# A change to a kernel

A Trainium2 kernel in raw Bass. Each change is traced through the code before it is run; then its result is given, and at the end why.

## The inputs

From the reference program:

~~~python
D_MODEL = 1024
BATCH = 1
SEQ = 512
DEPTH = 1
D_MIX = D_MODEL
D_HGRN = D_MIX // 2
HGRN_HEAD_DIM = 128
HGRN_HEADS = D_HGRN // HGRN_HEAD_DIM
HGRN_CHUNK = 64
D_ATTN = D_MIX - D_HGRN
ATTN_HEAD_DIM = 64
ATTN_HEADS = D_ATTN // ATTN_HEAD_DIM
DILATED_PATTERNS = ((128, 1), (512, 4), (2048, 16))
D_IN_PROJ = 4 * D_HGRN + 3 * D_ATTN
N_EXPERTS = 32
TOP_K = 4
D_EXPERT = D_MODEL
SWIGLU_ALPHA = 1.702
SWIGLU_LIMIT = 7.0
MOE_BLOCK = 128
NORM_EPS = 1e-6
kernel_name = 'hymba_hgrn2_dilated_moe_block'
_drawn_inputs = setup_inputs
def setup_inputs(seed: int = 0) -> dict:
    key = jax.random.key(seed)
    ks = jax.random.split(key, 16)
    f32 = jnp.float32
    nrm = lambda k, shape, scale: jax.random.normal(k, shape, f32) * scale
    return {
        'x': jax.random.normal(ks[0], (BATCH, SEQ, D_MODEL), f32),
        'norm1_g': 1.0 + nrm(ks[1], (DEPTH, D_MODEL), 0.02),
        'w_in': nrm(ks[2], (DEPTH, D_MODEL, D_IN_PROJ), D_MODEL ** -0.5),
        'hgrn_lb_logits': nrm(ks[3], (DEPTH + 1, D_HGRN), 0.5),
        'hgrn_norm_g': 1.0 + nrm(ks[4], (DEPTH, D_HGRN), 0.02),
        'attn_norm_g': 1.0 + nrm(ks[5], (DEPTH, D_ATTN), 0.02),
        'w_out': nrm(ks[6], (DEPTH, D_MIX, D_MODEL), D_MIX ** -0.5),
        'norm2_g': 1.0 + nrm(ks[7], (DEPTH, D_MODEL), 0.02),
        'router_w': nrm(ks[8], (DEPTH, D_MODEL, N_EXPERTS), D_MODEL ** -0.5),
        'router_b': nrm(ks[9], (DEPTH, N_EXPERTS), 0.01),
        'w_up': nrm(ks[10], (DEPTH, N_EXPERTS, D_MODEL, 2 * D_EXPERT), D_MODEL ** -0.5),
        'b_up': nrm(ks[11], (DEPTH, N_EXPERTS, 2 * D_EXPERT), 0.01),
        'w_down': nrm(ks[12], (DEPTH, N_EXPERTS, D_EXPERT, D_MODEL), D_EXPERT ** -0.5),
        'b_down': nrm(ks[13], (DEPTH, N_EXPERTS, D_MODEL), 0.01),
        'final_norm_g': 1.0 + nrm(ks[14], (D_MODEL,), 0.02),
    }
def setup_inputs(seed=0):
    import zlib
    import numpy as np
    out = dict(_drawn_inputs(seed))
    spreads = {}
    factors = {'hgrn_norm_g': 3.163, 'b_up': 8.0, 'b_down': 8.0, 'final_norm_g': 2.872}
    for name, (base, spread) in spreads.items():
        noise = np.random.default_rng([zlib.crc32(name.encode()), seed]).standard_normal(out[name].shape)
        drawn = base * np.exp(spread * noise) if base else spread * noise
        out[name] = __import__('jax').numpy.asarray(drawn.astype(out[name].dtype))
    for name, factor in factors.items():
        out[name] = (out[name] * factor).astype(out[name].dtype)
    return out
~~~

## The kernel

This version passes the check below. Parts that the changes do not touch are left out, as marked.

~~~python
import math
from contextlib import ExitStack
import numpy as np
import concourse.bass as bass
from concourse import mybir
F32 = mybir.dt.float32
F32R = mybir.dt.float32r
I32 = mybir.dt.int32
ALU = mybir.AluOpType
ACT = mybir.ActivationFunctionType
AX = mybir.AxisListType
P = 128
SEQ = 512
TT = SEQ // P
D = 1024
DK = D // P
# ... lines 17 to 22 left out
NE = 32
TOPK = 4
# ... lines 25 to 30 left out
MAXX = 16
# ... lines 32 to 34 left out
UPC = DK
DNC = DK // 2
NC = UPC + DNC
def shape_constants():
# ... lines 39 to 43 left out
    cols["before"] = (p < f) * 1.0
    cols["iota"] = np.broadcast_to(f, (P, P)) * 1.0
# ... lines 46 to 54 left out
    cols["chunk_go"] = np.broadcast_to((np.arange(SEQ) % CH != 0)[None, :], (P, SEQ)) * 1.0
    cols["tile_go"] = np.broadcast_to((np.arange(TT * NE) % NE != 0)[None, :], (P, TT * NE)) * 1.0
    cols["tok"] = P * np.arange(TT)[None, :] + p - SEQ
    cols["dump_row"] = np.concatenate([SEQ + p, 0 * p], 1)
    cols["expert_row"] = (p % NE == np.arange(NE + 2)[None, :]) * 1.0
    cols["item"] = np.broadcast_to(np.arange(MAXX)[None, :], (P, MAXX)) * 1.0
    at, where = 0, {}
# ... lines 62 to 65 left out
def hybrid_moe_block(nc, x, norm1_g, w_in, lb_logits, hgrn_g, attn_g, w_out, norm2_g, router_w,
# ... lines 67 to 74 left out
    with ctx:
        sems = {}
        def S(name):
            if name not in sems:
                sems[name] = ctx.enter_context(nc.semaphore(name))
            return sems[name]
        top = [16512]
        def at(name, shape, dt=F32):
            size = int(np.prod(shape[1:])) * 4
            t = nc.alloc_sbuf_tensor_at(name, shape, dt, offset=top[0])
            top[0] += -(-size // 32) * 32
            return t
        CW = max(b for _, b in where.values())
        C = at("shape_consts", [P, CW])
        def cst(name):
            a, b = where[name]
            return C[:, a:b]
        ident, ones = cst("ident"), cst("ones")
# ... lines 93 to 99 stand in the diff
        rb_row = at("rb_row", [1, NE])
        shared = top[0]
        def over(name, shape, offset, dt=F32):
            return nc.alloc_sbuf_tensor_at(name, shape, dt, offset=offset)
        X = at("x_rows", [P, TT, D])
        ht0 = top[0]
        HT = at("h_T", [P, DK, SEQ])
        wb0 = top[0]
        Wb = at("w_buf", [P, 2, DK, 512])
        fk0 = top[0]
# ... lines 110 to 112 left out
        g0 = top[0]
        G = at("gate_T", [P, HH, SEQ])
        v0 = top[0]
# ... lines 116 to 119 left out
        oa0 = top[0]
        OA = at("attn_rows", [P, TT, HALF])
        rw_sb = at("router_w_sb", [P, DK, NE])
        hg0 = top[0]
# ... lines 124 to 138 left out
        HX = over("h_high", [P, DK, SEQ], ht0, F32R)
        HL = over("h_low", [P, DK, SEQ], shared, F32R)
        WPH = over("w_in_high", [P, 4, DK, P], wb0, F32R)
        WPL = over("w_in_low", [P, 4, DK, P], wb0 + 16384, F32R)
        WPR = over("w_in_raw", [P, 2, DK, P], oa0)
        XN = over("x_scaled", [P, TT, D], fk0)
        junk = over("x_sq", [P, D], g0)
        ZR = over("zero_rows", [P, D], hg0)
        E = over("scores", [P, 2, 1280], fk0)
        PTs = over("probs_T", [P, 2, 1280], fk0 + 10240)
        osq = over("attn_sq", [P, TT, DH], fk0 + 20480)
        assert fk0 + 20480 + 1024 <= g0
        H2T = HT[:, 0:HH, :].rearrange("p k s -> p (k s)").rearrange("p (b k m) -> p b k m", b=2, m=P)
        H2 = over("h2_rows", [P, TT, D], v0)
        G2 = over("g2_rows", [P, D], v0 + 16384)
        bias_raw = over("bias_raw", [64, NF + D], v0 + 20480)
        LG = over("router_work", [P, 8, TT * NE], oa0)
        assert v0 + 20480 + 12288 <= oa0 and oa0 + 8192 <= hg0
        top[0] = hg0
        raw = [at(f"w_raw{n}", [P, NF]) for n in range(6)]
        end = max(top[0], hg0 + 46 * 1024 + 512)
        assert end <= nc.sbuf_usable_end, (end, nc.sbuf_usable_end)
        raw += [over(f"w_raw{n}", [P, NF], fk0 + (n - 6) * 8192) for n in range(6, 9)]
        raw += [over(f"w_raw{n}", [P, NF], fk0 + (n - RAW) * 8192) for n in range(9, RAW)]
        assert fk0 + 3 * 8192 <= g0
        wh = over("w_high", [P, SPL, NF], g0, F32R)
        wl = over("w_low", [P, SPL, NF], g0 + SPL * 8192, F32R)
        assert g0 + 2 * SPL * 8192 <= hg0
        top[0] = shared
# ... lines 168 to 173 stand in the diff
        ah = at("a_high", [P, DK, P], F32R)
        al0 = top[0]
        al = at("a_low", [P, DK, P], F32R)
        Y = at("y_rows", [P, D])
        SEL = at("slot_sel", [P, TT, P])
        BSU = at("bias_sel_up", [64, P], F32R)
        BSD = at("bias_sel_down", [64, P], F32R)
        IDXG = at("gather_rows", [P, 1], I32)
# ... lines 182 to 187 stand in the diff
        PS = ctx.enter_context(nc.psum_tensor("psum", [P, 8, 512], F32))
        vec_T = small[:, 0:24]
        g1c, lbc, hgc, agc = small[:, 0:8], small[:, 8:16], small[:, 16:20], small[:, 20:24]
        ss1, r1 = small[:, 24:28], small[:, 28:32]
        lbe = small[:, 32:40]
        lbm, lbz, lb, oml = small[:, 40:44], small[:, 44:48], small[:, 48:52], small[:, 52:56]
        mx, nmx = small[:, 56:64], small[:, 64:72]
        den, rden = small[:, 72:80], small[:, 80:88]
        ss2, r2 = small[:, 88:92], small[:, 92:96]
        ssa, ra = small[:, 96:128], small[:, 128:160]
        dec = small[:, 160:192]
        rtmp = small[:, 192:224]
        top8 = small[:, 224:256].rearrange("p (t n) -> p t n", n=8)
# ... lines 201 to 206 stand in the diff
            jobs += [(g, j) for j in range(4)]
        BETWEEN = ("g", "aq", "ak", "av")
        for h in range(HH):
            g = BETWEEN[h]
# ... lines 211 to 226 left out
        jobs += [("pos",)]
# ... lines 228 to 243 left out
        GROUPS = {"f": 1, "g": 3, "q": 0, "v": 2, "aq": 4, "ak": 5, "av": 6}
        GORDER = ["f", "q", "v", "g", "aq", "ak", "av"]
# ... lines 246 to 253 left out
        Tflat = PS[:, 6:8, :].rearrange("p b f -> p (b f)")
        Uflat = PS[:, 0:4, :].rearrange("p b (f two) -> p (b f) two", two=2)
        Yflat = PS[:, 4:6, :].rearrange("p b f -> p (b f)")
        raw_landed = [S(f"raw_landed{s}") for s in range(RAW)]
# ... lines 258 to 263 stand in the diff
        y_ready = S("y_ready")
        class Chunks:
            def __init__(self, reg, mul, off):
                self.reg, self.mul, self.off = reg, mul, off
# ... lines 268 to 275 left out
        CHUNKS = [("up", c) for c in range(UPC)] + [("down", c) for c in range(DNC)]
        FIRST = Chunks(0, 0, 0)
        SECOND = Chunks(0, 0, UPC)
        END = Chunks(0, 0, UPC + NC * (NE - 1))
        def main_chunks(e):
# ... lines 281 to 294 stand in the diff
            xv = x.rearrange("(t p) d -> p t d", p=P)
            for i in range(TT):
                sp.dma_start(X[:, i, :], xv[:, i, :]).then_inc(S(f"x_in{i}"), 16)
# ... lines 298 to 303 left out
            for c in range(4 * len(GORDER)):
# ... lines 305 to 312 left out
                col = GROUPS[GORDER[c // 4]] * 512 + c % 4 * P
                sp.dma_start(WPR[:, c % 2, :, :], w_in[:, col:col + P].rearrange("(k p) n -> p k n", p=P)
# ... lines 315 to 319 left out
            sp.dma_start(X[:, :, :], xv).then_inc(S("x_again"), 16)
            def load(q, n, m, e):
# ... lines 322 to 324 left out
                if kind == "up":
                    src = w_up[bass.ds(e, 1), c * P:(c + 1) * P, :].rearrange("e p n -> p (e n)")
                    dst = raw[q.slot(m, RAW)][:, :]
                else:
                    src = w_down[bass.ds(e, 1), 2 * c * P:2 * (c + 1) * P, :].rearrange("e (t p) n -> p (e t) n", p=P)
                    dst = raw[q.slot(m, RAW)][:, :].rearrange("p (t n) -> p t n", t=2)
                sp.dma_start(dst, src).then_inc(raw_landed[q.slot(m, RAW)], 16)
            def step(q, e_up, e_down, first=0):
                for n in range(first, NC):
                    e = e_up if n < UPC else e_down
                    if e is not None:
                        load(q, n, n if e_up is not None else n - UPC, e)
            freed(sp, "o", HH - 1)
            for n in range(6):
                load(FIRST, n, n, 0)
# ... lines 340 to 345 left out
            load(FIRST, 6, 6, 0)
            load(FIRST, 7, 7, 0)
            load(SECOND, 0, 0, 1)
            accv = acc_dram[0:SEQ, :].rearrange("(t p) d -> p t d", p=P)
            norv = normed_dram[0:SEQ, :].rearrange("(t p) d -> p t d", p=P)
            for i in range(TT):
                for n in range(2):
                    freed(sp, "x2", i, n)
                sp.dma_start(accv[:, i, :], X[:, i, :]).then_inc(S("rows_out"), 16)
                sp.wait_ge(S("h2_rows"), i + 1)
                sp.dma_start(norv[:, i, :], H2[:, i, :]).then_inc(S("rows_out"), 16)
            for n in range(1, 4):
                load(SECOND, n, n, 1)
            step(SECOND, 1, 0, first=4)
            with sp.Fori(2, NE) as e:
                step(main_chunks(e), e, e - 1)
            step(END, None, NE - 1)
            sp.wait_ge(S("items_ready"), 1)
            nx = sp.value_load(CNT[0:1, 0:1], min_val=0, max_val=MAXX)
            with sp.Fori(0, MAXX) as j:
                with sp.If(nx > j):
                    ex = sp.value_load(CNT[0:1, bass.ds(j + MAXX, 1)], min_val=0, max_val=NE - 1)
                    step(over_chunks(j), ex, ex)
            sp.wait_ge(blocks_added, nx + (NE + 1))
# ... lines 370 to 375 left out
                sp.dma_start(outv[:, i, :], YF[:, i, :]).then_inc(S("stored"), 16)
            sp.wait_ge(S("stored"), 16 * TT)
        @block.gpsimd
# ... lines 379 to 392 stand in the diff
                pool.indirect_dma_start(acc_dram, bass.IndirectOffsetOnAxis(IDXS[:, 0:1], 0), Y[:, :], None,
                                        compute_op=ALU.add).then_inc(acc_added, 16)
                pool.wait_ge(acc_added, (q + 1) * 16)
                pool.sem_inc(blocks_added, 1)
# ... lines 397 to 417 stand in the diff
            b = h % 2
            if h >= 2:
                full(act, "o", h - 2)
# ... lines 421 to 424 left out
            act.activation(KE[:, b, :], DD[:, :], ACT.Exp, scale=-1.0).then_inc(S("exps"), 1)
# ... lines 426 to 429 left out
        def _(act):
            act.wait_ge(S("warm"), 1)
            act.activation(warm[:, 1:2], warm[:, 0:1], ACT.Sqrt).then_inc(S("tables"), 1)
            for i in range(TT):
# ... lines 434 to 436 left out
                act.activation(junk[:, :], X[:, i, :], ACT.Square, accum_out=ss1[:, i:i + 1]).then_inc(S("ss1"), 1)
            act.wait_ge(S("mean_eps"), 1)
            root(act, r1, ss1)
            for i in range(TT // 2):
                act.wait_ge(S("r1"), 1)
                act.activation(XN[:, i, :], X[:, i, :], ACT.Copy, scale=r1[:, i:i + 1]).then_inc(S("xn"), 1)
            def w_high(c):
# ... lines 444 to 446 left out
                act.activation(WPH[:, c % 4, :, :], WPR[:, c % 2, :, :], ACT.Copy).then_inc(S("w_in_high"), 1)
# ... lines 448 to 450 left out
            for k in range(DK):
                full(act, "hT", k)
                act.activation(HX[:, k, :], bank("hT", k), ACT.Copy, scale=g1c[:, k:k + 1]).then_inc(S("h_high"), 1)
# ... lines 454 to 461 left out
            for h in range(HH):
                full(act, "q", h)
                act.activation(Q[:, h, :], bank("q", h), ACT.Copy).then_inc(free_sem("q", h), 1)
# ... lines 465 to 469 left out
            for j in range(4):
                full(act, "v", j)
                act.activation(V[:, j, :], bank("v", j), ACT.Copy).then_inc(free_sem("v", j), 1)
            for c in range(12, 16):
                w_high(c)
            def projected(h, j):
# ... lines 476 to 479 left out
                else:
                    buf = {"aq": AQ, "ak": AK, "av": AV}[g]
                    act.activation(buf[:, j, :], bank(g, j), ACT.Copy).then_inc(free_sem(g, j), 1)
# ... lines 483 to 502 left out
            for h in range(AH):
                for i in range(TT):
                    act.wait_ge(S("neg_max"), TT * h + i + 1)
                    s = E[:, h % 2, EOFF[i]:EOFF[i] + P * (i + 1)]
                    act.activation(s, s, ACT.Exp, bias=nmx[:, TT * (h % 2) + i:TT * (h % 2) + i + 1], scale=DH ** -0.5,
                                   accum_out=den[:, TT * (h % 2) + i:TT * (h % 2) + i + 1]).then_inc(S("probs"), 1)
                for c in range(3):
# ... lines 510 to 515 left out
                    act.activation(PTs[:, h % 2, lo:hi], bank("pt", h, c)[:, 0:hi - lo], ACT.Copy
# ... lines 517 to 519 left out
            for j in range(4):
                full(act, "oT", j)
                act.activation(HT[:, 4 + j, :], bank("oT", j), ACT.Copy, scale=agc[:, j:j + 1]
                               ).then_inc(free_sem("oT", j), 1)
            for i in range(TT + 1):
                if i < TT:
                    for n in range(2):
                        freed(act, "x2", i, n)
                    act.activation(H2[:, i, :], X[:, i, :], ACT.Square, accum_out=ss2[:, i:i + 1]).then_inc(S("ss2"), 1)
                    act.wait_ge(S("mean_eps"), 3 + i)
                    root(act, r2[:, i:i + 1], ss2[:, i:i + 1])
                if i:
# ... lines 532 to 534 left out
                    act.activation(H2T[:, (i - 1) % 2, 4:8, :], bank("h2T", i - 1, 1).rearrange("p (k m) -> p k m", m=P),
                                   ACT.Copy).then_inc(free_sem("h2T", i - 1, 1), 1)
            act.wait_ge(S("lg_shifted"), 1)
            act.activation(LG[:, 1, :], LG[:, 1, :], ACT.Exp).then_inc(S("lg_exp"), 1)
            act.activation(warm[:, 2:3], warm[:, 0:1], ACT.Silu).then_inc(S("tables"), 1)
            def cast(q, n, m):
# ... lines 541 to 543 left out
                act.activation(wh[:, q.slot(m, SPL), :], raw[q.slot(m, RAW)][:, :], ACT.Copy).then_inc(wh_ready, 1)
            def x_high(e, use):
                act.wait_ge(t_full, use + 1)
                act.activation(xh[:, :, :].rearrange("p k m -> p (k m)"), Tflat, ACT.Copy).then_inc(xh_ready, 1)
            def a_high(q, use):
                act.wait_ge(t_full, use + 1)
                act.activation(ah[:, :, :].rearrange("p k m -> p (k m)"), Tflat, ACT.Copy, scale=1.0 / ALPHA
                               ).then_inc(ah_ready, 1)
            def silu(q, up_chunks_end):
                act.wait_ge(chunk_used, up_chunks_end)
                if not isinstance(q, int) or q:
                    act.wait_ge(a_ready, q)
                act.activation(LN[:, :], Uflat[:, :, 1], ACT.Copy, bias=1.0).then_inc(lin_ready, 1)
                act.activation(SG[:, :], Uflat[:, :, 0], ACT.Silu, scale=ALPHA).then_inc(u_free, 1)
# ... lines 558 to 564 stand in the diff
                    if (n < UPC and up) or (n >= UPC and down):
                        cast(q, n, n if up else n - UPC)
                    if n == 1 and y:
                        gated(e - 2, e - 2, q.count(0, 0))
                    if n == 3 and down:
# ... lines 570 to 576 stand in the diff
            x_high(0, X0)
            for n in range(SPL, UPC):
                cast(FIRST, n, n)
            cast(SECOND, 0, 0)
            cast(SECOND, 1, 1)
            act.wait_ge(chunk_used, FIRST.count(UPC - 1, 1))
            x_high(1, X1)
            silu(0, FIRST.count(UPC - 1, 1))
            step(1, SECOND, True, True, False, first=2)
            with act.Fori(2, NE) as e:
                step(e, main_chunks(e), True, True, True)
            gated(NE - 2, NE - 2, END.count(0))
            a_high(NE - 1, use_a(NE - 1))
            for n in range(UPC, NC):
                cast(END, n, n - UPC)
# ... lines 592 to 594 left out
            with act.Fori(0, MAXX) as j:
                with act.If(nx > j):
                    q = over_chunks(j)
                    x_high(j, j * 3 + (OVER + 1))
                    for n in range(UPC):
                        cast(q, n, n)
                    silu(j + NE, q.count(UPC - 1, 1))
                    a_high(j + NE, j * 3 + (OVER + 2))
                    for n in range(UPC, NC):
# ... lines 604 to 611 left out
        def _(dve):
            link_count = [0]
            def link(ins):
                link_count[0] += 1
                ins.then_inc(S("dve_link"), 1)
                dve.wait_ge(S("dve_link"), link_count[0])
            def mean_eps(dst, src, n):
                dve.tensor_scalar(dst, src, 1.0 / n, EPS, ALU.mult, ALU.add).then_inc(S("mean_eps"), 1)
            roots = [0]
            def refined(r, mean, tmp):
# ... lines 622 to 624 left out
                link(dve.tensor_tensor(tmp, r, r, ALU.mult))
                link(dve.scalar_tensor_tensor(tmp, tmp, -0.5, mean, ALU.mult, ALU.mult))
                return dve.scalar_tensor_tensor(r, tmp, 1.5, r, ALU.add, ALU.mult)
            def spread(col, n):
                return col.unsqueeze(2).broadcast_to([P, col.shape[1], n])
# ... lines 630 to 633 left out
            for i in range(TT // 2, TT):
                dve.tensor_scalar(XN[:, i, :], X[:, i, :], r1[:, i:i + 1], None, ALU.mult).then_inc(S("xn_rest"), 1)
# ... lines 636 to 644 left out
            for k in range(DK):
                dve.wait_ge(S("h_high"), k + 1)
                dve.scalar_tensor_tensor(HL[:, k, :], bank("hT", k), g1c[:, k:k + 1], HX[:, k, :].bitcast(F32),
                                         ALU.mult, ALU.subtract).then_inc(free_sem("hT", k), 1)
# ... lines 649 to 658 left out
            for h in range(HH):
                freed(dve, "f", h)
                link(dve.tensor_scalar(F[:, h, :], F[:, h, :], oml[:, h:h + 1], lb[:, h:h + 1], ALU.mult, ALU.add))
                dve.tensor_scalar(K[:, h, :], F[:, h, :], -1.0, 1.0, ALU.mult, ALU.add).then_inc(S("f_ready"), 1)
# ... lines 663 to 684 left out
            def scaled(h):
# ... lines 686 to 689 left out
                for buf, by in ((QE, Q), (KE, K), (KD, K), (QB, Q)):
                    dve.tensor_tensor(buf[:, b, :], buf[:, b, :], by[:, h, :], ALU.mult).then_inc(S("qk_scaled"), 1)
# ... lines 692 to 695 left out
            for h in range(HH):
# ... lines 697 to 735 left out
                dve.tensor_scalar(RM[:, :], bank("ss", h), 1.0 / P, EPS, ALU.mult, ALU.add).then_inc(free_sem("ss", h), 1)
# ... lines 737 to 739 left out
                dve.tensor_tensor(G[:, h, :], bank("o", h), R[:, :], ALU.mult).then_inc(free_sem("o", h), 1)
# ... lines 741 to 764 left out
            for h in range(AH):
# ... lines 766 to 779 left out
                dve.tensor_tensor(OA[:, :, h * DH:(h + 1) * DH], bank("pv", h)[:, 0:TT * DH].rearrange("p (t d) -> p t d", d=DH),
                                  spread(rden[:, b:b + TT], DH), ALU.mult).then_inc(free_sem("pv", h), 1)
# ... lines 782 to 787 left out
            for h in range(AH):
                oh = OA[:, :, h * DH:(h + 1) * DH]
                dve.tensor_tensor(oh, oh, spread(ra[:, TT * h:TT * (h + 1)], DH), ALU.mult).then_inc(S("attn_read"), 1)
# ... lines 791 to 797 left out
            for i in range(TT + 2):
# ... lines 799 to 814 left out
                if i >= 2:
                    full(dve, "lg", i - 2)
                    tile = slice((i - 2) * NE, (i - 1) * NE)
                    dve.tensor_copy(LG[:, 0, tile], bank("lg", i - 2)[:, 0:NE]).then_inc(free_sem("lg", i - 2), 1)
# ... lines 819 to 827 left out
            link(dve.tensor_tensor_scan(LG[:, 4, :], cst("tile_go"), LG[:, 3, :], 0.0, ALU.mult, ALU.add))
            link(dve.tensor_reduce(rt[:, 0, :], lgv(2), AX.X, ALU.add))
            link(dve.tensor_scalar(rt[:, 0, :], rt[:, 0, :], -1.0, float(TOPK), ALU.mult, ALU.add))
            link(dve.tensor_tensor(lgv(4), lgv(4), spread(rt[:, 0, :], NE), ALU.is_le))
            link(dve.tensor_tensor(LG[:, 3, :], LG[:, 3, :], LG[:, 4, :], ALU.mult))
            link(dve.tensor_tensor(LG[:, 2, :], LG[:, 2, :], LG[:, 3, :], ALU.add))
            dve.memset(LG[:, 3, 0:NE], 0.0).then_inc(S("selected"), 1)
            dve.wait_ge(S("selected"), 1)
            dve.wait_ge(S("lg_exp"), 1)
            link(dve.tensor_tensor(LG[:, 1, :], LG[:, 1, :], LG[:, 2, :], ALU.mult))
            link(dve.tensor_reduce(rt[:, 1, :], lgv(1), AX.X, ALU.add))
            link(dve.reciprocal(rt[:, 1, :], rt[:, 1, :]))
            link(dve.memset(pos_t[:, :, :], -1.0))
            link(dve.memset(vals_t[:, :, :, :], 0.0))
            link(dve.tensor_tensor(vals_t[:, :, 0:NE, 1:2].rearrange("p t e o -> p t (e o)"), lgv(1), spread(rt[:, 1, :], NE), ALU.mult))
            full(dve, "pos")
            link(dve.scalar_tensor_tensor(LG[:, 5, :], bank("pos")[:, 0:TT * NE], 1.0, LG[:, 2, :], ALU.add, ALU.mult))
            link(dve.tensor_copy(counts, bank("pos")[:, TT * NE:TT * NE + NE]))
            link(dve.tensor_scalar(pos_t[:, :, 0:NE], lgv(5), -1.0, None, ALU.add))
            link(dve.tensor_scalar(lgv(7), pos_t[:, :, 0:NE], float(P), None, ALU.is_ge))
            link(dve.scalar_tensor_tensor(lgv(7), pos_t[:, :, 0:NE], float(2 * P), lgv(7), ALU.is_ge, ALU.add))
            link(dve.scalar_tensor_tensor(lgv(7), pos_t[:, :, 0:NE], float(3 * P), lgv(7), ALU.is_ge, ALU.add))
            link(dve.scalar_tensor_tensor(lgv(7), lgv(7), -float(P), pos_t[:, :, 0:NE], ALU.mult, ALU.add))
            link(dve.tensor_tensor(vals_t[:, :, 0:NE, 0:1].rearrange("p t e o -> p t (e o)"), spread(cst("tok"), NE), lgv(7), ALU.subtract))
            dve.wait_ge(S("rows_out"), 32 * TT)
            full(dve, "pos")
            dve.tensor_copy(CNT[:, 2:3], bank("pos")[:, 0:1]).then_inc(S("front_done"), 1)
            def overflow_items():
                cnt = counts
                ext, last = small[:, 96:128], small[:, 128:160]
                link(dve.tensor_scalar(ext, cnt, float(P), None, ALU.is_gt))
                link(dve.scalar_tensor_tensor(ext, cnt, float(2 * P), ext, ALU.is_gt, ALU.add))
                link(dve.scalar_tensor_tensor(ext, cnt, float(3 * P), ext, ALU.is_gt, ALU.add))
                link(dve.tensor_tensor_scan(last, ones[:, 0:NE], ext, 0.0, ALU.mult, ALU.add))
                before, ends = items[:, 0, :, :], items[:, 1, :, :]
                lasts = last.unsqueeze(1).broadcast_to([P, MAXX, NE])
                link(dve.tensor_tensor(before, lasts, spread(cst("item"), NE), ALU.is_le))
                link(dve.tensor_reduce(itf[:, :], before, AX.X, ALU.add))
                link(dve.tensor_tensor(ends, before, lasts, ALU.mult))
                link(dve.tensor_reduce(block_off[:, :], ends, AX.X, ALU.max))
                link(dve.scalar_tensor_tensor(block_off[:, :], block_off[:, :], -1.0, cst("item"), ALU.add, ALU.subtract))
                link(dve.tensor_scalar(block_off[:, :], block_off[:, :], float(P), None, ALU.mult))
                link(dve.tensor_copy(CNT[:, MAXX:2 * MAXX], itf[:, :]))
                link(dve.tensor_copy(CNT[:, 0:1], last[:, NE - 1:NE]))
                dve.tensor_copy(CNT[:, 1:2], last[:, NE - 1:NE]).then_inc(S("items_ready"), 1)
            def make_sel(col, offset=None):
                for i in range(TT):
                    p_col = pos_t[:, i, bass.ds(col, 1)]
                    if offset is None:
                        ins = dve.tensor_scalar(SEL[:, i, :], cst("iota"), p_col, None, ALU.is_equal)
# ... lines 878 to 890 stand in the diff
                                  wh[:, q.slot(m, SPL), :].bitcast(F32), ALU.subtract).then_inc(wl_ready, 1)
            def x_low(g, use):
                dve.wait_ge(xh_ready, g + 1)
                dve.tensor_tensor(xl[:, :, :].rearrange("p k m -> p (k m)"), Tflat,
                                  xh[:, :, :].rearrange("p k m -> p (k m)").bitcast(F32), ALU.subtract).then_inc(t_free, 1)
            def a_low(q):
                dve.wait_ge(ah_ready, q + 1)
                dve.scalar_tensor_tensor(al[:, :, :].rearrange("p k m -> p (k m)"), Tflat, 1.0 / ALPHA,
                                         ah[:, :, :].rearrange("p k m -> p (k m)").bitcast(F32), ALU.mult, ALU.subtract
                                         ).then_inc(t_free, 1)
# ... lines 901 to 930 stand in the diff
                        x_low(e + 1, None)
# ... lines 932 to 964 stand in the diff
                    ex = dve.value_load(CNT[0:1, bass.ds(j + MAXX, 1)], min_val=0, max_val=NE - 1)
# ... lines 966 to 972 stand in the diff
                    for n in range(UPC):
                        split(q, n)
                    swiglu(j + NE)
# ... lines 976 to 982 stand in the diff
                mean_eps(ss1[:, i:i + 1], ss1[:, i:i + 1], D)
                link(refined(r1[:, i:i + 1], ss1[:, i:i + 1], rtmp[:, 0:1]))
                dve.scalar_tensor_tensor(YF[:, i, :], XF[:, i, :], r1[:, i:i + 1], GF[:, :], ALU.mult, ALU.mult
                                         ).then_inc(S("out_ready"), 1)
        @block.tensor
        def _(pe):
# ... lines 989 to 1009 left out
            def project(g, j):
                c = 4 * GORDER.index(g) + j
                rows = g in ("v", "av")
                pe.wait_ge(S("w_in_low"), c - j + 4 if rows else c + 1)
                o = begin(g, j)
                for k in range(DK):
                    if c == 0:
                        freed(pe, "hT", k)
                    for h_part, w_part in ((HL, WPH), (HX, WPH), (HX, WPL)):
                        if rows:
                            ins = pe.matmul(blocks_of(o), h_part[:, k, j * P:(j + 1) * P], w_part[:, :, k, :],
                                            start=(k == 0 and h_part is HL), stop=(k == DK - 1 and w_part is WPL))
                        else:
                            ins = pe.matmul(o, w_part[:, j, k, :], h_part[:, k, :],
                                            start=(k == 0 and h_part is HL), stop=(k == DK - 1 and w_part is WPL))
# ... lines 1025 to 1159 left out
            o = begin("pos")
            sel = LG[:, 2, :].rearrange("p (t e) -> p t e", e=NE)
            counts_of = o[:, 0:(TT + 1) * NE].rearrange("p (t e) -> p t e", e=NE)
            pe.matmul(o[:, 0:(TT + 1) * NE], cst("before"), LG[:, 2:4, :].rearrange("p n e -> p (n e)")[:, 0:(TT + 1) * NE],
                      start=True, stop=False, skip_group_check=True)
            for t in range(TT):
# ... lines 1166 to 1177 stand in the diff
                pe.wait_ge(t_free, use)
                for k in range(DK):
                    ins = pe.transpose(T[:, k, :], XG[:, k * P:(k + 1) * P], ident)
                ins.then_inc(t_full, 1)
            def a_transposed(q, use):
                pe.wait_ge(a_ready, q + 1)
                pe.wait_ge(t_free, use)
                for k in range(DK):
                    ins = pe.transpose(T[:, k, :], GL[:, k * P:(k + 1) * P], ident)
                ins.then_inc(t_full, 1)
            def products(o, high, low, w_high, w_low, width, last):
                for x_part, w_part in ((low, w_high), (high, w_high), (high, w_low)):
                    for j in range(width // 512):
                        ins = pe.matmul(o[:, j, :], x_part, w_part[:, j * 512:(j + 1) * 512], start=False,
                                        stop=(last and x_part is high and w_part is w_low))
                return ins
            def up(ordinal, q, bias_ordinal, x_use):
                pe.wait_ge(bsu_ready, bias_ordinal + 1)
                pe.wait_ge(t_free, x_use + 1)
                if not isinstance(ordinal, int) or ordinal:
                    pe.wait_ge(u_free, ordinal)
                for j in range(4):
                    pe.matmul(U[:, j, :], BSU[:, :], bias_hl[:, j * 512:(j + 1) * 512], start=True, stop=False)
# ... lines 1201 to 1204 left out
            def down(ordinal, a_use):
                pe.wait_ge(bsd_ready, ordinal + 1)
                pe.wait_ge(t_free, a_use + 1)
                if not isinstance(ordinal, int) or ordinal:
# ... lines 1209 to 1211 left out
            def down_chunk(q, m, c, last=False):
                pe.wait_ge(wl_ready, q.count(m, 1))
                s = q.slot(m, SPL)
                for t in range(2):
                    k = 2 * c + t
                    ins = products(Yp, ah[:, k, :], al[:, k, :], wh[:, s, t * D:(t + 1) * D], wl[:, s, t * D:(t + 1) * D],
                                   D, last and t == 1)
# ... lines 1219 to 1232 stand in the diff
                    a_transposed(e - 1, use_a(e - 1))
                if has_down:
                    down(e - 1, use_a(e - 1))
                for c in range(DNC):
                    if has_down:
                        ins = down_chunk(q, (UPC if has_up else 0) + c, c, c == DNC - 1)
                        ins.then_inc(chunk_used, 1)
# ... lines 1240 to 1246 stand in the diff
            with pe.Fori(2, NE) as e:
                step(e, main_chunks(e), True, True)
            step(NE, END, False, True)
            pe.wait_ge(S("items_ready"), 1)
            nx = pe.value_load(CNT[0:1, 0:1], min_val=0, max_val=MAXX)
            with pe.Fori(0, MAXX) as j:
# ... lines 1253 to 1259 stand in the diff
                        up_chunk(q, c, c, c == UPC - 1).then_inc(chunk_used, 1)
                    a_transposed(j + NE, j * 3 + (OVER + 2))
                    down(j + NE, j * 3 + (OVER + 2))
                    for c in range(DNC):
                        down_chunk(q, UPC + c, c, c == DNC - 1).then_inc(chunk_used, 1)
# ... lines 1265 to 1278 left out
~~~

## The check

Each version is built for the chip and then run in the instruction-level simulator with its race detector on. The run must end, and the outputs must be finite and agree with the reference within bounds. A version can fail by a data race, a semaphore race, a deadlock, NaN or inf, wrong values, a read of memory that it has not written, or a refusal by the build. The simulator fills memory that was never written with NaN and refuses most reads of bytes that still belong to an earlier tile.

## Change 1, to the kernel above

~~~diff
--- before.py
+++ after.py
@@ -93,7 +93,8 @@
         bias_hl = at("bias_hl", [64, NF + D], F32R)
         pos_t = at("pos_t", [P, TT, NE + 2])
         vals_t = at("vals_t", [P, TT, NE + 2, 2])
-        slot_t = at("slot_t", [P, NE + 2, 2])
+        row_t = at("row_t", [P, NE + 2], I32)
+        gate_t = at("gate_t", [P, NE + 2])
         block_off = at("block_off", [P, MAXX])
         small = at("small", [P, 320])
         CNT = at("counts_i", [P, 2 * MAXX + 8], I32)
@@ -168,6 +169,7 @@
         XG = at("gathered", [P, D])
         xh = at("x_high", [P, DK, P], F32R)
         xl = at("x_low", [P, DK, P], F32R)
+        gl0 = top[0]
         GL = at("glu", [P, D])
         LN = at("lin", [P, D])
         SG = at("sig", [P, D])
@@ -182,6 +184,9 @@
         IDXS = at("scatter_rows", [P, 1], I32)
         assert top[0] <= fk0 - 3 * 8192
         items = over("item_work", [P, 2, MAXX, NE], al0)
+        TA = over("turn_sel", [P, TT, TOPK, P], gl0 + 4096)
+        TB = over("turn_vals", [P, TOPK, TT, NE, 2], gl0)
+        TW = over("turn_work", [P, 2, TT * NE], al0)
         XF = over("final_rows", [P, TT, D], shared)
         GF = over("final_g_rows", [P, D], shared + 16384)
         YF = over("final_out", [P, TT, D], shared + 16384 + 4096)
@@ -201,6 +206,7 @@
         rt = small[:, 256:264].rearrange("p (a t) -> p a t", t=TT)
         itf = small[:, 264:280]
         warm = small[:, 280:283]
+        turn_pos = small[:, 96:112].rearrange("p (k t) -> p k t", t=TT)
         counts = small[:, 288:320]
         jobs = [("vec",)] + [("hT", k) for k in range(DK)]
         for g in ("f", "q", "v"):
@@ -258,6 +264,7 @@
         wh_ready, wl_ready, chunk_used = S("wh_ready"), S("wl_ready"), S("chunk_used")
         t_full, t_free = S("t_full"), S("t_free")
         sel_ready, idxg_ready, idxs_ready = S("sel_ready"), S("idxg_ready"), S("idxs_ready")
+        slot_ready, turns_ready = S("slot_ready"), S("turns_ready")
         gathered, acc_added, blocks_added = S("gathered"), S("acc_added"), S("blocks_added")
         xh_ready, ah_ready, bsu_ready, bsd_ready = S("xh_ready"), S("ah_ready"), S("bsu_ready"), S("bsd_ready")
         u_free, lin_ready, lin_clipped, a_ready = S("u_free"), S("lin_ready"), S("lin_clipped"), S("a_ready")
@@ -281,14 +288,12 @@
             return Chunks(e, NC, UPC - NC)
         def over_chunks(j):
             return Chunks(j, NC, NC * NE)
-        SEL0, SEL1, X0, SEL2, X1 = range(5)
+        SEL0, X0, TURNS, X1 = range(4)
         def use_a(e):
-            return e * 3 + 5
-        def use_sel(e):
-            return e * 3 - 3
+            return e * 2 + 4
         def use_x(e):
-            return e * 3 + 1
-        OVER = 5 + 3 * (NE - 1) + 1
+            return e * 2 + 1
+        OVER = use_x(NE) + 2
         block = ctx.enter_context(nc.Block())
         @block.sync
         def _(sp):
@@ -379,14 +384,18 @@
         def _(pool):
             pool.memset(warm[:, 0:1], 1.0).then_inc(S("warm"), 1)
             pool.memset(ZR[:, :], 0.0).then_inc(S("zero_rows"), 1)
-            def gather(g, x_before):
+            def gather(g, col, x_before):
+                if x_before is not None:
+                    pool.wait_ge(gathered, g * 16)
+                    pool.wait_ge(t_full, x_before + 1)
+                pool.sem_inc(S("rows_wanted"), 1)
+                pool.tensor_copy(IDXG[:, 0:1], row_t[:, bass.ds(col, 1)]).then_inc(idxg_ready, 1)
                 pool.wait_ge(idxg_ready, g + 1)
-                if x_before is not None:
-                    pool.wait_ge(t_full, x_before + 1)
                 pool.sem_inc(S("gathers_begun"), 1)
                 pool.indirect_dma_start(XG[:, :], None, normed_dram, bass.IndirectOffsetOnAxis(IDXG[:, 0:1], 0)
                                         ).then_inc(gathered, 16)
-            def scatter(q):
+            def scatter(q, col):
+                pool.tensor_copy(IDXS[:, 0:1], row_t[:, bass.ds(col, 1)]).then_inc(idxs_ready, 1)
                 pool.wait_ge(y_ready, q + 1)
                 pool.wait_ge(idxs_ready, q + 1)
                 pool.sem_inc(S("scatters_begun"), 1)
@@ -397,21 +406,25 @@
             pool.wait_ge(S("zeros_out"), 32)
             pool.wait_ge(S("rows_out"), 32 * TT)
             pool.sem_inc(blocks_added, 1)
-            gather(0, None)
-            gather(1, X0)
-            gather(2, X1)
-            gather(3, use_x(2))
+            pool.wait_ge(slot_ready, 1)
+            gather(0, 0, None)
+            pool.wait_ge(turns_ready, 1)
+            gather(1, 1, X0)
+            gather(2, 2, X1)
+            gather(3, 3, use_x(2))
             with pool.Fori(2, NE) as e:
-                scatter(e - 2)
-                gather(e + 2, use_x(e + 1))
-            scatter(NE - 2)
-            scatter(NE - 1)
+                scatter(e - 2, e - 2)
+                gather(e + 2, e + 2, use_x(e + 1))
+            scatter(NE - 2, NE - 2)
+            scatter(NE - 1, NE - 1)
             pool.wait_ge(S("items_ready"), 1)
             nx = pool.value_load(CNT[0:1, 0:1], min_val=0, max_val=MAXX)
             with pool.Fori(0, MAXX) as j:
                 with pool.If(nx > j):
-                    gather(j + NE + 2, None)
-                    scatter(j + NE)
+                    pool.wait_ge(slot_ready, j + 2)
+                    pool.wait_ge(gathered, (j + (NE + 2)) * 16)
+                    gather(j + NE + 2, 0, None)
+                    scatter(j + NE, 0)
         def root(act, r, mean):
             act.activation(r, mean, ACT.Sqrt).then_inc(S("root"), 1)
         def hgrn_exps(act, h):
@@ -558,7 +571,7 @@
             def gated(q, column, down_chunks_end):
                 act.wait_ge(chunk_used, down_chunks_end)
                 act.wait_ge(blocks_added, q + 1)
-                act.activation(Y[:, :], Yflat, ACT.Copy, scale=slot_t[:, bass.ds(column, 1), 1:2].rearrange("p a b -> p (a b)")
+                act.activation(Y[:, :], Yflat, ACT.Copy, scale=gate_t[:, bass.ds(column, 1)]
                                ).then_inc(y_ready, 1)
             def step(e, q, up, down, y, first=0):
                 for n in range(first, NC):
@@ -570,7 +583,7 @@
                         a_high(e - 1, use_a(e - 1))
                     if n == 10 and up:
                         silu(e, q.count(UPC - 1, 1))
-                        x_high(e + 1, use_x(e + 1) if down else X1)
+                        x_high(e + 1, use_x(e + 1))
             act.wait_ge(S("front_done"), 1)
             for n in range(SPL):
                 cast(FIRST, n, n)
@@ -878,13 +891,37 @@
                     else:
                         ins = dve.tensor_scalar(SEL[:, i, :], cst("iota"), p_col, offset, ALU.subtract, ALU.is_equal)
                     ins.then_inc(sel_ready, 1)
-            def slot_rows(g, use, col, before=True):
+            def slot_rows(use, col):
                 dve.wait_ge(t_full, use + 1)
-                if before:
-                    dve.wait_ge(gathered, g * 16)
-                dve.tensor_tensor(IDXG[:, 0:1], Tflat[:, 0:1], cst("dump_row")[:, 0:1], ALU.add).then_inc(idxg_ready, 1)
-                dve.tensor_tensor(slot_t[:, bass.ds(col, 1), :].rearrange("p a b -> p (a b)"), Tflat[:, 0:2], cst("dump_row"), ALU.add
-                                  ).then_inc(t_free, 1)
+                dve.tensor_tensor(row_t[:, bass.ds(col, 1)], Tflat[:, 0:1], cst("dump_row")[:, 0:1], ALU.add
+                                  ).then_inc(slot_ready, 1)
+                dve.tensor_copy(gate_t[:, bass.ds(col, 1)], Tflat[:, 1:2]).then_inc(t_free, 1)
+            def turn_values():
+                sel, pos = LG[:, 2, :], LG[:, 7, :]
+                toks = spread(cst("tok"), NE)
+                link(dve.tensor_scalar(pos, LG[:, 5, :], -1.0, None, ALU.add))
+                link(dve.tensor_tensor_scan(LG[:, 4, :], cst("tile_go"), sel, 0.0, ALU.mult, ALU.add))
+                for k in range(TOPK):
+                    mine = TW[:, k % 2, :]
+                    link(dve.scalar_tensor_tensor(mine, LG[:, 4, :], float(k + 1), sel, ALU.is_equal, ALU.mult))
+                    grid = mine.rearrange("p (t e) -> p t e", e=NE)
+                    dve.tensor_tensor(TB[:, k, :, :, 0:1].rearrange("p t e o -> p t (e o)"), grid, toks, ALU.mult)
+                    dve.tensor_tensor(TB[:, k, :, :, 1:2].rearrange("p t e o -> p t (e o)"), grid,
+                                      vals_t[:, :, 0:NE, 1:2].rearrange("p t e o -> p t (e o)"), ALU.mult)
+                    link(dve.tensor_tensor(mine, mine, pos, ALU.mult))
+                    link(dve.tensor_reduce(turn_pos[:, k, :], grid, AX.X, ALU.add))
+            def turn_sels():
+                for i in range(TT):
+                    for k in range(TOPK):
+                        ins = dve.tensor_scalar(TA[:, i, k, :], cst("iota"), turn_pos[:, k, i:i + 1], None, ALU.is_equal)
+                ins.then_inc(S("turn_sels"), 1)
+            def turn_rows():
+                dve.wait_ge(t_full, TURNS + 1)
+                rows = Tflat[:, 0:2 * NE].rearrange("p (e two) -> p e two", two=2)
+                dump = cst("dump_row")[:, 0:1]
+                dve.tensor_copy(row_t[:, NE:NE + 2], dump.broadcast_to([P, 2]))
+                dve.tensor_scalar(row_t[:, 1:NE], rows[:, 1:NE, 0], dump, None, ALU.add).then_inc(turns_ready, 1)
+                dve.tensor_copy(gate_t[:, 1:NE], rows[:, 1:NE, 1]).then_inc(t_free, 1)
             def split(q, m):
                 dve.wait_ge(wh_ready, q.count(m, 1))
                 dve.tensor_tensor(wl[:, q.slot(m, SPL), :], raw[q.slot(m, RAW)][:, :],
@@ -901,30 +938,19 @@
             def bias_row(buf, col, done):
                 dve.tensor_scalar(buf[:, :], ones[0:64, :], cst("expert_row")[0:64, bass.ds(col, 1)], None, ALU.mult
                                   ).then_inc(done, 1)
-            def scatter_rows(q, col):
-                dve.wait_ge(blocks_added, q + 1)
-                dve.tensor_copy(IDXS[:, 0:1], slot_t[:, bass.ds(col, 1), 0:1].rearrange("p a b -> p (a b)")).then_inc(idxs_ready, 1)
             def swiglu(q):
                 dve.wait_ge(lin_ready, q + 1)
                 dve.tensor_scalar(LN[:, :], LN[:, :], LIMIT + 1.0, 1.0 - LIMIT, ALU.min, ALU.max).then_inc(lin_clipped, 1)
                 dve.wait_ge(u_free, q + 1)
                 dve.wait_ge(lin_clipped, q + 1)
                 dve.scalar_tensor_tensor(GL[:, :], SG[:, :], SILU_LIMIT, LN[:, :], ALU.min, ALU.mult).then_inc(a_ready, 1)
-            def step(e, q, up, down, y, first=0):
+            def step(e, q, up, down, first=0):
                 for n in range(first, NC):
                     if (n < UPC and up) or (n >= UPC and down):
                         split(q, n if up else n - UPC)
-                    if n == 0 and y:
-                        scatter_rows(e - 2, e - 2)
-                    if n == 2 and up:
-                        make_sel(e + 2)
-                        if not y:
-                            overflow_items()
                     if n == 3 and down:
                         a_low(e - 1)
                         bias_row(BSD, e - 1, bsd_ready)
-                    if n == 6 and up:
-                        slot_rows(e + 2, use_sel(e + 2) if down else SEL2, e + 2)
                     if n == 9 and up:
                         bias_row(BSU, e + 1, bsu_ready)
                     if n == 10 and up:
@@ -932,33 +958,31 @@
                     if n == 11 and up:
                         swiglu(e)
             make_sel(0)
-            slot_rows(0, SEL0, 0, before=False)
             bias_row(BSU, 0, bsu_ready)
-            make_sel(1)
+            slot_rows(SEL0, 0)
             split(FIRST, 0)
-            slot_rows(1, SEL1, 1)
             split(FIRST, 1)
+            turn_values()
             x_low(0, X0)
-            for n in range(2, UPC):
+            split(FIRST, 2)
+            turn_sels()
+            for n in range(3, UPC):
                 split(FIRST, n)
-                if n == 2:
-                    make_sel(2)
-                if n == 6:
-                    slot_rows(2, SEL2, 2)
+                if n == 4:
+                    turn_rows()
             split(SECOND, 0)
             split(SECOND, 1)
             bias_row(BSU, 1, bsu_ready)
             x_low(1, X1)
             swiglu(0)
-            step(1, SECOND, True, True, False, first=2)
+            step(1, SECOND, True, True, first=2)
+            overflow_items()
             with dve.Fori(2, NE) as e:
-                step(e, main_chunks(e), True, True, True)
-            scatter_rows(NE - 2, NE - 2)
+                step(e, main_chunks(e), True, True)
             a_low(NE - 1)
             bias_row(BSD, NE - 1, bsd_ready)
             for n in range(UPC, NC):
                 split(END, n - UPC)
-            scatter_rows(NE - 1, NE - 1)
             nx = dve.value_load(CNT[0:1, 0:1], min_val=0, max_val=MAXX)
             with dve.Fori(0, MAXX) as j:
                 with dve.If(nx > j):
@@ -966,7 +990,7 @@
                     q = over_chunks(j)
                     dve.wait_ge(blocks_added, j + NE + 1)
                     make_sel(ex, block_off[:, bass.ds(j, 1)])
-                    slot_rows(j + NE + 2, j * 3 + OVER, 0)
+                    slot_rows(j * 3 + OVER, 0)
                     bias_row(BSU, ex, bsu_ready)
                     bias_row(BSD, ex, bsd_ready)
                     x_low(j + NE + 1, None)
@@ -976,7 +1000,6 @@
                     a_low(j + NE)
                     for n in range(UPC, NC):
                         split(q, n)
-                    scatter_rows(j + NE, 0)
             dve.wait_ge(S("gf_in"), 16)
             for i in range(TT):
                 dve.wait_ge(S("ssf"), i + 1)
@@ -1166,12 +1189,20 @@
                 ins = pe.matmul(counts_of[:, t + 1:, :], ones, sel[:, t:t + 1, :].broadcast_to([P, TT - t, NE]), start=False,
                                 stop=(t == TT - 1), skip_group_check=True)
             ins.then_inc(full_sem("pos"), 1)
-            def select(g, use, col):
-                pe.wait_ge(sel_ready, g * TT + TT)
+            def select(n, use, col):
+                pe.wait_ge(sel_ready, n * TT + TT)
                 pe.wait_ge(t_free, use)
                 for i in range(TT):
                     ins = pe.matmul(Tflat[:, 0:2], SEL[:, i, :], vals_t[:, i, bass.ds(col, 1), :].rearrange("p a b -> p (a b)"),
                                     start=(i == 0), stop=(i == TT - 1))
+                ins.then_inc(t_full, 1)
+            def turns():
+                pe.wait_ge(S("turn_sels"), 1)
+                pe.wait_ge(t_free, TURNS)
+                for i in range(TT):
+                    for k in range(TOPK):
+                        ins = pe.matmul(Tflat[:, 0:2 * NE], TA[:, i, k, :], TB[:, k, i, :, :].rearrange("p e o -> p (e o)"),
+                                        start=(i + k == 0), stop=(i + k == TT + TOPK - 2))
                 ins.then_inc(t_full, 1)
             def x_transposed(g, use):
                 pe.wait_ge(gathered, (g + 1) * 16)
@@ -1219,14 +1250,14 @@
                 return ins
             def step(e, q, has_up, has_down):
                 if has_up:
-                    up(e, q, e, use_x(e) if not isinstance(e, int) or e > 1 else (X0, X1)[e])
+                    up(e, q, e, use_x(e))
                     for c in range(UPC):
                         ins = up_chunk(q, c, c, c == UPC - 1)
                         ins.then_inc(chunk_used, 1)
                         if c == 1 and has_down:
                             a_transposed(e - 1, use_a(e - 1))
-                        if c == 4:
-                            select(e + 2, use_sel(e + 2) if has_down else SEL2, e + 2)
+                        if c == 2 and not has_down:
+                            turns()
                         if c == 6 and not has_down:
                             x_transposed(e + 1, X1)
                 else:
@@ -1240,7 +1271,6 @@
                     if c == 0 and has_up and has_down:
                         x_transposed(e + 1, use_x(e + 1))
             select(0, SEL0, 0)
-            select(1, SEL1, 1)
             x_transposed(0, X0)
             step(0, FIRST, True, False)
             step(1, SECOND, True, True)
@@ -1253,7 +1283,7 @@
                 with pe.If(nx > j):
                     ex = pe.value_load(CNT[0:1, bass.ds(j + MAXX, 1)], min_val=0, max_val=NE - 1)
                     q = over_chunks(j)
-                    select(j + NE + 2, j * 3 + OVER, ex)
+                    select(j + 1, j * 3 + OVER, ex)
                     x_transposed(j + NE + 2, j * 3 + (OVER + 1))
                     up(j + NE, q, j + NE + 1, j * 3 + (OVER + 1))
                     for c in range(UPC):
~~~

### Trace

1. Hunks in order.
 - Allocation: `slot_t` (288 B) becomes `row_t` I32 and `gate_t` (160 B each), so `shared` moves up 32 B. The full SBUF total cannot be formed from the printed constants.
 - Aliases: `gl0`; `TB` at `gl0`, `TA` at `gl0 + 4096`, `TW` at `al0`; `turn_pos` in `small[:, 96:112]`.
 - Semaphores `slot_ready` and `turns_ready`, with a new numbering of T-bank uses.
 - Pool: the `IDXG` and `IDXS` copies move to Pool.
 - ACT: gate read from `gate_t`; `x_high` always takes `use_x(e + 1)`.
 - DVE: `slot_rows` rewritten; `turn_values`, `turn_sels`, `turn_rows` added; `scatter_rows` removed; per-expert selection removed from `step`; `overflow_items()` moved from n == 2 of step 1 to after that step.
 - PE: `turns()` added after chunk 2 of step 0; later `select` calls removed, except in the overflow loop.

2. Sizes of the aliases. `TB` is 4·4·32·2·4 = 4096 B, exactly `GL`. `TA` is 4·4·128·4 = 8192 B, exactly `LN` and `SG`. `TW` is 2·128·4 = 1024 B, the start of `al`. `items` is 2·16·32·4 = 4096 B at `al0`, exactly all of `al` (8·128·4).

3. Is the region free when `turn_values` writes it? `GL` sits at shared + 12288, formerly `X` tile 3; `LN`/`SG` lie over `HT`. DVE passed `dve.wait_ge(S("rows_out"), 32 * TT)` and `full(dve, "lg", i - 2)`, so the stores of `X` and the router matmuls are finished. Free.

4. Is `LG` still whole? It starts at `oa0`, at least g0 + 40960 by the assert on `v0`. With SPL = 3, wl slot 2 covers g0 + 40960 to 49152. `turn_values()` stands before `split(FIRST, 2)` on the same engine and ends in a `link`, whose wait covers its reads, so they come first. The wh slots end at g0 + 24576. A smaller SPL does not reach `LG` at all.

5. Turn arithmetic. The scan restarts every 32 columns through `tile_go`, so a token's four chosen experts get counts 1 to 4. `is_equal` with k + 1, times `sel`, leaves one expert per k. `mine * pos` reduced over experts gives its slot; a slot of 128 or more matches no iota column and drops out, which suits the overflow path. `TB` is written before `mine` is overwritten, and the links cover the dependent reads. `start` is true only at i + k = 0 and `stop` only at 6 = 4 + 4 − 2, so each is true once. The output is 64 fp32 columns, in one bank.

6. T-bank uses on PE: select 0, x(0) 1, turns 2, x(1) 3, a(0) 4, x(2) 5, a(1) 6. `use_a(0)` = 4, `use_x(1)` = 3, `use_x(2)` = 5. A middle trip, e = 16: a(15) = 34, x(17) = 35. Last trip e = 31: a(30) = 64, x(32) = 65; then a(31) = 66 and OVER = 65 + 2 = 67. DVE frees in the same order: slot_rows, x_low(0), turn_rows, x_low(1), a_low(0). The numbering agrees.

7. Could the start deadlock? `turns()` waits for `turn_sels`, issued after `split(FIRST, 2)`, and for t_free 2 from `x_low(0)`. DVE's `turn_rows` follows split 4; with SPL = 3 that split needs chunk 1 used, which PE does before `turns()`. Of the two new semaphores, Pool's `gather(0)` needs only `slot_ready` 1, and DVE gives that before `x_low(0)`. No cycle.

8. `TA`/`TB` against later writers. ACT writes `LN` in `silu(0)` after `chunk_used` reaches 8; PE ran `turns()` after chunk 2, and the Trainium skill's TensorE page says matmuls complete in program order. `GL` is written after `lin_ready`, which follows the same wait. Ordered.

9. Pool copies. `gather` waits `gathered, g * 16` before rewriting `IDXG`; the first gather has no predecessor, and the overflow call has that wait in front of it. `scatter` ends in `acc_added, (q + 1) * 16`, so the next `IDXS` copy follows it. Columns 32 and 33 of `row_t` come from the `broadcast_to` copy, queued before the instruction that raises `turns_ready`; VectorE is strict FIFO. All operands are in SBUF, legal for Pool.

10. The moved `overflow_items()`. It writes `before` = `items[:, 0]` (al bytes 0–2047, k = 0..3) and `ends` = `items[:, 1]` (bytes 2048–4095, k = 4..7). At its old place, n == 2 of step 1, it preceded `a_low(0)` at n == 3, so no `al` data was alive. Now `a_low(0)` has filled `al`, and PE reads it in step 1: `products(Yp, ah[:, k, :], al[:, k, :], ...)` with k = 2c + t, for chunks 8 to 11. Has DVE waited for those reads?

11. DVE's waits at the end of step 1:
 - n == 10: `x_low(2)` waits for `xh_ready` 3. ACT's `x_high(2)` needs PE's `x_transposed(2)`, issued after c == 0. This proves chunk 8 done (k = 0, 1).
 - n == 11: split waits for the cast of chunk 11, which can prove only that an earlier holder of the slot was used: chunk 8 with SPL = 3. The cast's own wait line is left out, but it cannot wait for chunk 11, because PE needs this very split first: `pe.wait_ge(wl_ready, q.count(m, 1))`.
 - `swiglu(1)` waits for `lin_ready`, `u_free` and `lin_clipped`. On `chunk_used`, ACT's `silu` behind them waits only for `q.count(UPC - 1, 1)`, the last up chunk.
 None covers down chunk 11.

12. Inside `overflow_items` every wait is a `dve_link` on DVE's own instructions. Four small operations precede the write of `before`. The write of `ends` hits k = 6 and 7, which chunk 11 reads as stationary operands. PE may begin chunk 11 only after split 11, at about the time DVE runs `swiglu(1)` and goes on to `items`. No semaphore makes DVE wait for PE, and PE does not wait for the items before chunk 11. This write after read is unordered for any SPL; with SPL = 3, chunks 9 and 10 are exposed too.

13. Remaining places. `turn_pos` shares `small` with `ext`, but `turn_sels` ran earlier on DVE, and the `lin_clipped` wait in `swiglu` covers its reads. The next `al` write, `a_low(1)`, follows `overflow_items` on the same queue, and every `items` access there is linked. In the overflow loop DVE waits `blocks_added, j + NE + 1` before rewriting column 0. `items_ready` is still raised before its readers need it.

14. Weighing. The new turn path closes everywhere traced. The fault is the move of `overflow_items` past the life of `al`, with no ordering against the last down products of expert 0. The missing order holds on every schedule, so the race detector should report DVE's `items` write against PE's `al` read. Had the timing let the bytes collide, wrong values would be the secondary effect. The forecast is a data race.

Verdict before the run: it fails with a data race (chance of passing: 5 in 100).

### Result

The version failed with a data race.

~~~text
RaceCondition: Single-core race (core 0)
WRITE(item_work_130) without proper synchronization with prior op READ(a_low_123) which is PE instruction #1494, but this WRITE is only synchronized with PE instructions through #1492.
Prior Instruction I-4530 :  PE Matmult out=[dt.float32@psum_set+2560:[[4096, 128], [1, 512]]] in=[dt.float32r@w_high_114_set+4608:[[6144, 128], [1, 512]], dt.float32r@a_low_123_set+256:[[1024, 128], [1, 128]]] start_tensor_calc=False stop_tensor_calc=False tile_size=(128, 128) tile_position=(0, 0) 
Current Instruction I-2369 : DVE TensorTensor wait:S[dve_link]>=170 out=[dt.float32@item_work_130_set:[[1024, 128], [1, 512]]] in=[dt.float32@small_56_set+128:[[320, 128], [0, 16], [1, 32]], dt.float32@shape_consts_49_set+1832:[[1848, 128], [1, 16], [0, 32]]] op=AluOpType.is_le  update:S[dve_link]++1
~~~

## Trying a fix

Steps 10 to 12 found it: DVE's `is_le` write of `item_work` spans `al` k = 0 to 3, while PE #1494 reads `a_low` at +256, k = 2, chunk 9; DVE is ordered only through #1492. `overflow_items()` must precede `a_low(0)`.

~~~diff
--- before.py
+++ after.py
@@ -976,6 +976,6 @@
             x_low(1, X1)
             swiglu(0)
+            overflow_items()
             step(1, SECOND, True, True, first=2)
-            overflow_items()
             with dve.Fori(2, NE) as e:
                 step(e, main_chunks(e), True, True)
~~~

Before step 1, `al` holds only the finished `TW` work, and `a_low(0)` overwrites `items` after their linked reads. `ext` replaces `turn_pos` after `turn_sels`; the `lin_clipped` wait in `swiglu(0)` covers that. The helper waits only on `dve_link`, so it adds no cycle, and its link numbers keep their order. Main and overflow loops, not reached cleanly before, could hide a second fault, but their counts traced closed. A pass is likely. Chance of passing: 89 in 100.

The patched version gave wrong values.

~~~text
output 0 (1, 512, 1024): relative error 3.380e-01 (under 2e-2 is asked for); farthest at (0, 399, 779): -4.229461193084717 for 1.2400935888290405
~~~

### A second try, on top of the first

The race is gone; a second fault that it hid now shows: output 0 has relative error 3.380e-01. `cst("tok")` is token − SEQ, and `dump_row` adds SEQ + p, where p is the slot. Expert 0 and the overflow path select `vals_t` column 0, built as `tok` minus `lgv(7)`, the slot within its block, so the sum is the token. Step 5 missed that `turn_values` puts bare `toks` into `TB`: `turn_rows` then yields token + slot for experts 1 to 31. A token of slot 5 is gathered and scattered five rows too far. The added `toks = spread(cst("tok"), NE)` is at fault. The repair must subtract the slot while empty slots keep SEQ + p; `vals_t` already holds that difference. Changing `turn_rows` instead would need a test for empty slots.

~~~diff
--- before.py
+++ after.py
@@ -899,5 +899,5 @@
             def turn_values():
                 sel, pos = LG[:, 2, :], LG[:, 7, :]
-                toks = spread(cst("tok"), NE)
+                toks = vals_t[:, :, 0:NE, 0:1].rearrange("p t e o -> p t (e o)")
                 link(dve.tensor_scalar(pos, LG[:, 5, :], -1.0, None, ALU.add))
                 link(dve.tensor_tensor_scan(LG[:, 4, :], cst("tile_go"), sel, 0.0, ALU.mult, ALU.add))
~~~

For slot s the matmul now gives token − SEQ − s, and `dump_row` restores the token; empty slots still give SEQ + s. Slots from 128 up match no iota column, so their reduced value does no harm. The strided view has the form of the gate column beside it, and its write is linked before use. No count, space or order changes. A further value fault behind this one is possible, but gates, positions and columns trace correctly. Chance of passing: 93 in 100.

The patched version passed the check.

The run confirms that both faults are gone in the simulator; the patched version was not run on a chip. The patch cures them. The call's place after step 1 is given up. Try 1's "must precede `a_low(0)`" is too strong: the call could stay after the step behind a `chunk_used` wait that covers chunk 11. Try 1's run tested the move alone; no run tested the `toks` line alone.

## Why change 1 failed

An alias that one engine reads may be rewritten by another only after those reads are known done. Before the change, its place in the queue and its `dve_link` waits put `items` ahead of `a_low(0)`. The Trainium skill's architecture page says engines synchronize only through semaphores, so a chip could multiply overwritten activations.

Second rule: a row offset that includes the slot needs a value from which the slot was subtracted.

The trace in hindsight. The forecast was right. Steps 10 to 12 decided it: `al` is live after `a_low(0)`, and DVE's waits prove only chunk 8. Step 12 leads with `ends` and chunk 11; the reported pair is `before` and chunk 9, which the step also lists as exposed at SPL = 3. The message's row length 6144 = 3 · 2048 settles SPL as 3.

Step 14 is false in "The new turn path closes everywhere traced": step 5 checked the masks and start flags but never added `dump_row`. The run after the first try showed the wrong values, and the patched version passed. The limit on the cast in step 11 was argued from printed PE waits, with the cast's own line left out.

To carry over. When a block that writes an aliased scratch buffer moves to a later place, list who fills and who reads the other name in between, and find the wait that proves the last read done. When a value is rebuilt on a new path, carry one example through to the final offset added to it.
